# A change to a kernel

A Trainium2 kernel in raw Bass. Each change is traced through the code before it is run; then its result is given, and at the end why.

## The inputs

From the reference program:

~~~python
D_MODEL = 1024
BATCH = 1
SEQ = 256
DEPTH = 4
N_MIXERS = 3
BLOCK = 128
N_BUCKETS = 32
MAX_DISTANCE = 128
N_BIAS_CH = 16
DA_HEADS = 8
DA_QK_DIM = 64
DA_V_DIM = 2 * DA_QK_DIM
SB_HEADS = 16
SB_DIM = D_MODEL // SB_HEADS
SW_Q_HEADS = 16
SW_KV_HEADS = 4
SW_DIM = 64
SW_WINDOW = 128
D_FF = 2752
CONV_W = 3
EPS = 1e-6
NEG = -1e30
N_A = (DEPTH + 2) // 3
N_B = (DEPTH + 1) // 3
N_C = DEPTH // 3
DEPTH_2 = 1
PLE_DIM = 256
D_POOL = 512
POOL_WINDOWS = (2, 4, 8, 16)
N_POOL_GROUPS = len(POOL_WINDOWS)
POOL_GROUP = D_POOL // N_POOL_GROUPS
D_ATTN = D_MODEL - D_POOL
N_HEADS = 8
HEAD_DIM = D_ATTN // N_HEADS
MOBA_BLOCK = 256
MOBA_TOPK = 3
Q_CHUNK = 32
NUM_BUCKETS = 32
D_FF_2 = 2816
CONV_WIDTH = 3
D_IN = D_POOL + 3 * D_ATTN
_drawn_inputs = setup_inputs
def setup_inputs(seed=0):
    out = dict(first_inputs(seed))
    for name, value in second_inputs(seed + 1).items():
        if name != "x":
            out[name + "_2"] = value
    return out
def setup_inputs(seed=0):
    import zlib
    import numpy as np
    out = dict(_drawn_inputs(seed))
    spreads = {}
    factors = {'sw_sinks': 4.085, 'conv_b_2': 5.066}
    for name, (base, spread) in spreads.items():
        noise = np.random.default_rng([zlib.crc32(name.encode()), seed]).standard_normal(out[name].shape)
        drawn = base * np.exp(spread * noise) if base else spread * noise
        out[name] = __import__('jax').numpy.asarray(drawn.astype(out[name].dtype))
    for name, factor in factors.items():
        out[name] = (out[name] * factor).astype(out[name].dtype)
    return out
~~~

## The kernel

This version passes the check below. Parts that the changes do not touch are left out, as marked.

~~~python
from contextlib import ExitStack
import numpy as np
import concourse.bass as bass
import concourse.mybir as mybir
from concourse.alu_op_type import AluOpType as ALU
F32 = mybir.dt.float32
F32R = mybir.dt.float32r
ACT = mybir.ActivationFunctionType
P = 128
S = 256
QB = 128
D = 1024
DT = D // P
FT = 22
RING = 3
STD = DT * 2 * P
DOWN = FT * P
GATE = STD + 2 * 2 * P
NEG = -1e30
EPS = 1e-6
CAUSAL = QB + S
NVEC = 383
PARAM = {}
# ... lines 24 to 28 left out
    PARAM[_name] = _n
    _n += _width
NPAR = _n
STAGES = []
SIZES = []
# ... lines 34 to 46 left out
HALF = P // 2
def lambda_init(layer):
    return 0.8 - 0.6 * float(np.exp(-0.3 * layer))
def build(nc, xT, w_std, w_down, w_gate, params, consts, lam, onehot, tables, pT, out):
    ctx = ExitStack()
    with ctx:
        def sb(name, shape, dt=F32):
            return ctx.enter_context(nc.sbuf_tensor(name, shape, dt))
        def sem(name):
            return ctx.enter_context(nc.semaphore(name))
        w_raw = sb("w_raw", [P, RING, DOWN])
# ... lines 58 to 65 stand in the diff
        cst = sb("cst", [P, 4 * P])
        ident, ones = cst[:, 0:P], cst[:, P:2 * P]
        neg_tri, neg_ones = cst[:, 2 * P:3 * P], cst[:, 3 * P:4 * P]
        proj = sb("proj", [P, 5, S])
        vtok = sb("vtok", [P, 2, S])
        tmp = sb("tmp", [P, 12, S])
        sq = sb("sq", [P, 2, 2 * S])
        acc = sb("acc", [P, 2 * S])
        rstd = sb("rstd", [P, S])
        small = sb("small", [P, 2, 5, 4])
# ... lines 76 to 86 stand in the diff
        tp = banks[5:7]
        ov = banks[7]
        arrived = [sem(f"arrived{s}") for s in range(RING)]
        hi_ready = sem("hi_ready")
        lo_ready = sem("lo_ready")
        half_hi = sem("half_hi")
        half_lo = sem("half_lo")
        used = sem("used")
        bank_free = sem("bank_free")
# ... lines 96 to 108 left out
        rstd_done = sem("rstd_done")
        raw_hi = sem("raw_hi")
        raw_lo = [sem(f"raw_lo{e}") for e in range(2)]
# ... lines 112 to 117 stand in the diff
        h_lo_odd = sem("h_lo_odd")
        conv_init = sem("conv_init")
        conv_part = sem("conv_part")
        gated = sem("gated")
        prod_done = sem("prod_done")
        act_hi_done = sem("act_hi_done")
        act_free = sem("act_free")
# ... lines 125 to 151 left out
        vec_sb = sem("vec_sb")
# ... lines 153 to 160 left out
        vec_dram = nc.dram_tensor("vec_dram", (3, 16, NVEC), F32, kind="Internal")
        def param(name, k=0, width=1):
            at = PARAM[name] + k
            return par[:, bass.ds(at, width)] if not isinstance(at, int) else par[:, at:at + width]
        def gain_of(app, k):
# ... lines 166 to 173 stand in the diff
            if app >= 8:
                return int(k not in ((1, 4), (1, 3, 5))[app - 8])
            return int(k >= 6 or (app % 2 and k % 2))
# ... lines 177 to 179 left out
        first_chunk = [c0 for kind, c0, _ in STAGES if kind in ("da", "sb", "sw", "mix", "up")]
        def slot_of(c0, k):
            return (c0 + k) % RING
# ... lines 183 to 199 left out
        def _(sp):
# ... lines 201 to 204 left out
            source = {STD: w_std, DOWN: w_down, GATE: w_gate}
            seen = {STD: 0, DOWN: 0, GATE: 0}
            def load(c, slot, width, row, wait=True):
                if wait:
                    sp.wait_ge(lo_ready, c - RING + 1)
                sp.dma_start(w_raw[:, slot, 0:width], source[width][row]).then_inc(arrived[slot], 16)
# ... lines 211 to 240 left out
        def _(act):
# ... lines 242 to 251 left out
            def next_split(c0, k, i=None):
                n = c0 + k + RING
                if i is None and n >= CHUNKS:
                    return
                shift = 0 if i is None else i * RING
                act.wait_ge(used, shift + (c0 + k + 1))
                turn = n // RING if i is None else i + n // RING
                split_hi(shift + n, n % RING, SIZES[n], turn)
# ... lines 260 to 349 left out
            for kind, c0, n in STAGES:
# ... lines 351 to 516 left out
                elif kind == "wo":
                    name = f"wo{layer}"
                    last_bank = val_bank[slot_of(c0, 3)]
                    def squared(k):
# ... lines 521 to 529 left out
                        else:
                            act.wait_ge(used, c0 + min(k, 3) + 1)
# ... lines 532 to 535 left out
                        done = act.copy(tmp[:, a:b, :].rearrange("p a b -> p (a b)"), source)
                        if k != 3:
                            done.then_inc(bank_free, 1)
                    def raw(*tiles):
# ... lines 540 to 568 left out
                        rms(SUMS["res_a"][2])
                    next_split(c0, 3)
                    split_h(app)
# ... lines 572 to 608 stand in the diff
                    turns = (n - 1 - RING) // RING
# ... lines 610 to 618 stand in the diff
                    name = f"down{layer}"
                    for k in range(DT):
                        if layer < 4:
# ... lines 622 to 625 left out
                        else:
                            act.wait_ge(used, c0 + k + 1)
                            squares(name, k, pj[slot_of(c0, k)][:, 0:S])
                            act.copy(tmp[:, k, :], pj[slot_of(c0, k)][:, 0:S]).then_inc(bank_free, 1)
                        if k < DT - 1:
                            next_split(c0, k)
                    if layer == 3:
# ... lines 633 to 639 left out
                        prev = "final"
                    elif layer == 4:
                        act.wait_ge(p_in, 16)
                        act.copy(act_hi[:, 0:2, :], u_sb[:, 0:2, :]).then_inc(p_hi, 1)
                        rms(SUMS[name][2])
                        for k in range(DT):
                            act.wait_ge(hf_done, app * DT + k + 1)
                            act.copy(h_hi[:, k, :], x[:, k, :]).then_inc(h_hi_done, 1)
                        next_split(c0, DT - 1)
                    else:
                        prev = name
                        postponed.append((c0, DT - 1))
                    layer += 1
                else:
                    for k in range(n):
                        act.wait_ge(used, c0 + k + 1)
                        act.activation(tmp[:, 2 * k:2 * k + 2, :].rearrange("p a b -> p (a b)"),
                                       pj[slot_of(c0, k)][:, :], ACT.Sigmoid).then_inc(sig_done, 1)
                        next_split(c0, k)
        @block.vector
        def _(dve):
# ... lines 661 to 663 left out
            def split_lo(c, slot, width):
                dve.wait_ge(hi_ready, c + 1)
                dve.tensor_tensor(w_lo[:, slot, 0:width], w_raw[:, slot, 0:width],
                                  w_hi[:, slot, 0:width].bitcast(F32), ALU.subtract).then_inc(lo_ready, 1)
# ... lines 668 to 675 left out
            def next_split(c0, k, i=None):
                n = c0 + k + RING
                if i is None and n >= CHUNKS:
                    return
                split_lo(n if i is None else i * RING + n, n % RING, SIZES[n])
# ... lines 681 to 715 left out
            def scaled_first(c, to, factors):
                dve.wait_ge(used, c + 1)
                for t, factor in enumerate(factors):
                    last = dve.scalar_tensor_tensor(to[:, t, :], pj[c % RING][:, t * S:t * S + S], factor,
# ... lines 720 to 748 left out
            def divide(s_half, slot, sink, base, lam_col=None):
                dve.wait_ge(exp_done, s_half + 1)
                done = 0
                def step(ins):
                    nonlocal done
                    done += 1
                    ins.then_inc(dve_step, 1)
                    dve.wait_ge(dve_step, base + done)
# ... lines 757 to 766 left out
                else:
# ... lines 768 to 772 left out
                    for qb, (a, b) in enumerate(spans):
                        last = dve.scalar_tensor_tensor(prob[:, slot, 0, a:b], prob[:, slot, 0, a:b],
# ... lines 775 to 778 left out
            def add_normed(gain, signal, after=None):
                def scaled(k):
                    dve.scalar_tensor_tensor(tmp[:, k, :], tmp[:, k, :], param(gain, k),
                                             rstd[:, :], ALU.mult, ALU.mult).then_inc(dve_step, 1)
                    steps[0] += 1
                scaled(0)
                for k in range(DT):
# ... lines 786 to 788 left out
                    dve.tensor_tensor(x[:, k, :], x[:, k, :], tmp[:, k, :], ALU.add).then_inc(signal, 1)
# ... lines 790 to 795 left out
            def head_normed(d_half, slot, da_layer):
                dve.wait_ge(head_rstd, d_half * 2 + 2)
                dve.scalar_tensor_tensor(u_sb[:, slot, :], u_sb[:, slot, :], odd[:, 4 + da_layer:5 + da_layer],
                                         u_sb[:, 2 + slot, :], ALU.mult, ALU.mult).then_inc(head_norm, 1)
# ... lines 800 to 811 left out
            def first_layer():
                for c in (1, 2):
                    split_lo(c, c, SIZES[c])
                dve.wait_ge(tab_in, 64)
                lam_sb = proj[:, 2:4, :]
                for l in range(2):
                    for a in range(2):
                        dve.tensor_tensor_reduce(tmp[:, 0, 64 * (2 * l + a):64 * (2 * l + a) + 64],
                                                 lam_sb[:, l, 128 * a:128 * a + 64],
                                                 lam_sb[:, l, 128 * a + 64:128 * a + 128], 1.0, 0.0,
                                                 ALU.mult, ALU.add, odd[:, 2 * l + a:2 * l + a + 1])\
                           .then_inc(lam_dots, 1)
                for t in range(3):
                    dve.wait_ge(vec_psum, t + 1)
                    dve.tensor_copy((sq[0:16, 0, 0:NVEC], sq[0:16, 1, 0:NVEC], acc[0:16, 0:NVEC])[t],
                                    banks[3 + t][0:16, 0:NVEC]).then_inc(vec_sb, 1)
                dve.wait_ge(lam_exp, 1)
                for l in range(2):
                    dve.tensor_tensor(odd[:, 2 * l:2 * l + 1], odd[:, 2 * l + 1:2 * l + 2], odd[:, 2 * l:2 * l + 1],
                                      ALU.subtract).then_inc(dve_step, 1)
                    dve.tensor_scalar(odd[:, 4 + l:5 + l], param("subln", l), 1.0 - lambda_init(3 * l), None,
                                      ALU.mult).then_inc(dve_step, 1)
                    steps[0] += 2
                wait_step()
                for l in range(2):
                    dve.tensor_scalar(odd[:, 2 * l:2 * l + 1], odd[:, 2 * l:2 * l + 1], -lambda_init(3 * l), None,
                                      ALU.add).then_inc(dve_step, 1)
# ... lines 839 to 854 left out
            prev = "x"
            for kind, c0, n in STAGES:
                if kind in ("da", "sb", "sw", "mix"):
# ... lines 858 to 874 left out
                    if kind in ("da", "mix"):
# ... lines 876 to 880 left out
                        def group(i, more):
# ... lines 882 to 892 left out
                            if not more and not da:
                                dve.wait_ge(pool_hi, 4)
                                for g in range(4):
                                    bank = pj[slot_of(g0, g // 2 * 2)]
                                    last = dve.scalar_tensor_tensor(act_lo[:, g, :], bank[:, g % 2 * S:g % 2 * S + S],
# ... lines 898 to 977 left out
                elif kind == "wo":
                    name = f"wo{layer}"
                    def added_to_x(k):
# ... lines 981 to 984 left out
                        else:
                            dve.wait_ge(used, c0 + min(k, 3) + 1)
                        (a, b), _, _ = sum_part(name, k)
                        xk = x[:, a:b, :].rearrange("p a b -> p (a b)")
                        bank = val_bank[slot_of(c0, 3)] if k == 4 else pj[slot_of(c0, k)]
# ... lines 990 to 1008 left out
                    else:
# ... lines 1010 to 1013 left out
                                next_split(c0, 2)
                        add_normed("mix_post", x_ready, behind)
                        normalise(app, SUMS["res_a"][2])
# ... lines 1017 to 1082 stand in the diff
                    for k in range(DT):
                        if layer < 4:
                            dve.wait_ge(used, c0 + k + 1)
                            dve.tensor_tensor(x[:, k, :], pj[slot_of(c0, k)][:, 0:S], x[:, k, :], ALU.add)\
                               .then_inc(x_main, 1)
                            dve.wait_ge(x_main, layer * DT + k + 1)
                            dve.tensor_tensor(x[:, k, :], pj[slot_of(c0, k)][:, S:2 * S], x[:, k, :], ALU.add)\
# ... lines 1090 to 1096 left out
                    if layer == 3:
                        dve.wait_ge(rstd_done, SUMS[name][2] + 1)
                        for k in range(DT):
                            dve.scalar_tensor_tensor(x[:, k, :], x[:, k, :], param("final_norm", k),
                                                     rstd[:, :], ALU.mult, ALU.mult).then_inc(x_ready, 1)
                            sum_behind("final", k)
                        postponed.append((c0, DT - 1))
                        prev = "final"
# ... lines 1105 to 1117 left out
                    else:
                        prev = name
# ... lines 1120 to 1131 left out
        def _(pool):
# ... lines 1133 to 1157 left out
            def step(ins):
                own[0] += 1
                ins.then_inc(pooled, 1)
                pool.wait_ge(pooled, own[0])
# ... lines 1162 to 1167 left out
            for kind, c0, n in STAGES:
                if kind in ("da", "sw", "mix"):
# ... lines 1170 to 1184 left out
                    if kind == "mix":
                        pool.wait_ge(bank_free, RING + c0 + 2)
                        for g, w in enumerate(WINDOWS):
# ... lines 1188 to 1193 left out
                            dst = sq[:, 1, 0:S]
# ... lines 1195 to 1226 left out
                    raw_low(app)
                    low_odd(app, hf)
                    app += 1
# ... lines 1230 to 1240 stand in the diff
                        pool.tensor_tensor(act_lo[rows, j, :], cval[rows, slot, :], act_hi[rows, j, :].bitcast(F32),
                                           ALU.subtract).then_inc(act_free, 1)
                    with pool.Fori(0, n // RING) as i:
# ... lines 1244 to 1247 left out
                    ffn += 1
                elif kind == "down":
                    if layer == 4:
                        pool.dma_start(u_sb[:, 0:2, :], pT).then_inc(p_in, 16)
# ... lines 1252 to 1256 left out
        def _(pe):
            def product(dst, weights, moving, start=True, stop=True, shared=False):
                for k, ((wh, wl), (xh, xl)) in enumerate(zip(weights, moving)):
                    first, last = start and k == 0, stop and k == len(weights) - 1
                    pe.matmul(dst, wh, xh, start=first, stop=False, skip_group_check=shared)
                    pe.matmul(dst, wh, xl, start=False, stop=False, skip_group_check=shared)
                    done = pe.matmul(dst, wl, xh, start=False, stop=last, skip_group_check=shared)
                return done
            def wide_product(bank, weights, moving, start, stop):
                for k, ((wh, wl), (xh, pair)) in enumerate(zip(weights, moving)):
                    pe.matmul(bank[:, 0:S], wl, xh, start=start and k == 0, stop=False, skip_group_check=True)
                    done = pe.matmul(bank[:, :], wh, pair, start=False, stop=stop and k == len(weights) - 1,
                                     skip_group_check=True)
                return done
            def chunk_ready(c):
                pe.wait_ge(lo_ready, c + 1)
                pe.wait_ge(bank_free, c + 1)
            def w_tile(slot, k, width, at):
                a = k * width + at
# ... lines 1276 to 1313 stand in the diff
                    return
                chunk_ready(c)
                outputs(slot, 0, pj[slot][:, 0:S])
                outputs(slot, 1, pj[slot][:, S:2 * S]).then_inc(used, 1)
            def project_half(c, slot, tile):
                if tile == 0:
                    chunk_ready(c)
                done = outputs(slot, tile, pj[slot][:, tile * S:tile * S + S])
                if tile:
                    done.then_inc(used, 1)
            def out_part(c, slot, tile, a, b, dst=None, start=None):
# ... lines 1325 to 1328 left out
                done = product(pj[slot][:, tile * S:tile * S + S] if dst is None else dst,
# ... lines 1330 to 1332 left out
                if tile and b == DT:
                    done.then_inc(used, 1)
                return done
            def project_tokens(slot, at, a, width, blocks=(0, 1)):
                for b in blocks:
                    done = product(pj[slot][:, at + b * width:at + (b + 1) * width],
# ... lines 1339 to 1341 left out
                if blocks[-1] == 1:
                    done.then_inc(used, 1)
# ... lines 1344 to 1346 left out
            def statistic(name):
# ... lines 1348 to 1351 left out
                for j in ((7,) if singles else (3, 4)):
                    _, (a, b), n = sum_part(name, j)
                    pe.wait_ge(sq_ready, parts + j + 1)
                    done = pe.matmul(ov[:, 0:S], ones, sq[:, n, a:b], start=False, stop=j in (7, 4))
                done.then_inc(stat_done, 1)
            def scores(s_half, q_tile, k_tile):
                if not isinstance(s_half, int) or s_half:
                    pe.wait_ge(scores_taken, s_half)
                for m in range(2):
# ... lines 1361 to 1364 left out
                    done = pe.matmul(sc[m][:, QB:CAUSAL], q[:, QB:S], k, start=True, stop=True)
                done.then_inc(scores_done, 1)
            def transposes(s_half, slot, maps):
                pe.wait_ge(probs_done, s_half + 1)
                for m in range(maps):
                    for b in range(3):
                        done = pe.transpose(tp[m][:, b * P:b * P + P], prob[:, slot, m, b * P:b * P + P], ident)
                done.then_inc(trans_done, 1)
            def heads(half, slot, columns):
# ... lines 1374 to 1376 left out
                for m, a in enumerate(columns):
                    to = ov[n * m:n * m + n, :]
                    pe.matmul(to[:, 0:S], vtok[:, 0, a:a + n], probT[:, slot, m, 0:S], start=True, stop=False)
                    done = pe.matmul(to[:, QB:S], vtok[:, 1, a:a + n], probT[:, slot, m, S:CAUSAL],
                                     start=False, stop=True)
                done.then_inc(pv_done, 1)
            def bias_vectors():
                pe.wait_ge(tab_in, 64)
                for t in range(3):
                    a = (0, 2, 0)[t]
                    pe.matmul(banks[3 + t][0:16, 0:NVEC], proj[0:33, 4, 16 * t:16 * t + 16],
                              u_sb[0:33, a:a + 2, :].rearrange("p a b -> p (a b)")[:, 0:NVEC],
                              start=True, stop=True).then_inc(vec_psum, 1)
            pe.wait_ge(consts_in, 16)
            statistic("x")
            half = s_half = d_half = ffn = app = layer = 0
            for kind, c0, n in STAGES:
                if kind in ("da", "mix"):
# ... lines 1395 to 1397 left out
                    for k in range(lead):
                        project(c0 + k, slot_of(c0, k), app, prev if k == 0 else None)
                    project(g0, slot_of(g0, 0), app if lead == 0 else None, prev if c0 else None)
# ... lines 1401 to 1406 left out
                    if c0 == 0:
                        pe.wait_ge(vec_sb, 3)
# ... lines 1409 to 1595 left out
                elif kind == "wo":
# ... lines 1597 to 1614 left out
                    for t, dst in enumerate((pj[slot][:, 0:S], val_bank[slot][:, 0:S])):
                        out_part(c0 + 3, slot, t, 0, DT // 2, dst, start=True)
                        if t == 0:
                            pe.wait_ge(lo_ready, c0 + 3 + 1)
                        done = out_part(c0 + 3, slot, t, DT // 2, DT, dst)
                        if t == 0:
                            done.then_inc(tile6_done, 1)
                    prev = f"wo{layer}"
                    if layer == 4:
                        statistic(prev)
                        prev = "res_a"
# ... lines 1626 to 1637 stand in the diff
                    for k in range((n - 2) // RING * RING + 2, n - 1):
                        up(c0 + k, slot_of(c0, k))
# ... lines 1640 to 1646 stand in the diff
                elif kind == "down":
                    def down(c, slot, a=0, b=FT):
                        if a == 0:
                            chunk_ready(c)
                        weights = [w_tile(slot, k, P, 0) for k in range(a, b)]
                        rows = [slice(0, HALF if layer < 4 and k == FT - 1 else P) for k in range(a, b)]
                        weights = [tuple(w[r, :] for w in pair) for r, pair in zip(rows, weights)]
                        if layer < 4:
                            hidden = [(act_hi[r, k, :], act_both[r, k, :, :].rearrange("p a b -> p (a b)"))
                                      for r, k in zip(rows, range(a, b))]
                            done = wide_product(pj[slot], weights, hidden, a == 0, b == FT)
                        else:
                            hidden = [(act_hi[r, k, :], act_lo[r, k, :]) for r, k in zip(rows, range(a, b))]
                            done = product(pj[slot][:, 0:S], weights, hidden, start=a == 0, stop=b == FT)
                        if b == FT:
                            done.then_inc(used, 1)
                    early = FT - 3
                    pe.wait_ge(act_free, RING + ffn * FT + early)
                    for k in range(2):
                        down(c0 + k, slot_of(c0, k), 0, early)
                    pe.wait_ge(act_free, RING + ffn * FT + FT)
# ... lines 1668 to 1672 left out
                    prev = f"down{layer}"
                    if layer >= 3:
                        statistic(prev)
                        prev = "final"
                    ffn += 1
                    layer += 1
                else:
                    def embedding(k):
                        slot = slot_of(c0, k)
                        chunk_ready(c0 + k)
                        for t in range(2):
                            product(val_bank[k % 3][:, t * S:t * S + S],
                                    [w_tile(slot, DT + f, 2 * P, t * P) for f in range(2)],
# ... lines 1686 to 1689 left out
                    slot0 = slot_of(c0, 0)
                    for k in range(n):
                        slot = slot_of(c0, k)
                        if k > 1:
# ... lines 1694 to 1700 stand in the diff
                        outputs(slot, 1, pj[slot][:, S:2 * S]).then_inc(used, 1)
def _rows(w):
    return w.reshape(-1, P, w.shape[-1]).transpose(1, 0, 2)
# ... lines 1704 to 1709 left out
def _buckets():
    dist = np.arange(NVEC) - 127
# ... lines 1712 to 1716 left out
def kernel(**inputs):
# ... lines 1718 to 1730 left out
    def ffn(up, dn, width):
# ... lines 1732 to 1767 left out
    par = np.zeros((P, NPAR), np.float32)
    def put(name, value, k=0):
# ... lines 1770 to 1777 left out
    for name, source in (("mix_pre", "g_mix_pre_2"), ("mix_post", "g_mix_post_2"),
                         ("ffn_pre", "g_ffn_pre_2"), ("ffn_post", "g_ffn_post_2")):
# ... lines 1780 to 1789 left out
    rows = np.arange(P)
# ... lines 1791 to 1815 left out
~~~

## The check

Each version is built for the chip and then run in the instruction-level simulator with its race detector on. The run must end, and the outputs must be finite and agree with the reference within bounds. A version can fail by a data race, a semaphore race, a deadlock, NaN or inf, wrong values, a read of memory that it has not written, or a refusal by the build. The simulator fills memory that was never written with NaN and refuses most reads of bytes that still belong to an earlier tile. The race detector takes semaphore waits and drains, with what follows from them, as order. Queue order serves between TensorE's matmuls and transposes, except in the row-tile case below; on another engine it does not order a compute instruction's write after an earlier compute instruction's read, whatever the distance. It also counts as data races, when nothing orders them, two engines on one PSUM bank and 32-partition quadrant, reads included; two matmuls from different row tiles of one tiling mode into one bank and quadrant; and two Pool instructions in which different Q7 cores both read or both write the same 16 partitions, the cores being counted from each operand's start partition. A wait on an engine's compute instruction covers its earlier compute instructions. Most reads of SBUF or PSUM bytes last written under another tensor's name are refused, padding included.

## Change 1, to the kernel above

~~~diff
--- before.py
+++ after.py
@@ -58,8 +58,8 @@
         w_hi = sb("w_hi", [P, RING, DOWN], F32R)
         w_lo = sb("w_lo", [P, RING, DOWN], F32R)
         x = sb("x", [P, DT, S])
-        h_hi = sb("h_hi", [P, DT, S], F32R)
-        h_lo = sb("h_lo", [P, DT, S], F32R)
+        h_both = sb("h_both", [P, DT, 2, S], F32R)
+        h_hi, h_lo = h_both[:, :, 0, :], h_both[:, :, 1, :]
         act_both = sb("act_both", [P, FT, 2, S], F32R)
         act_hi, act_lo = act_both[:, :, 0, :], act_both[:, :, 1, :]
         par = sb("par", [P, NPAR])
@@ -76,11 +76,13 @@
         odd = sb("odd", [P, 8])
         wait_mark = sb("wait_mark", [P, 2])
         u_sb = sb("u_sb", [P, 4, S])
+        up_sum = sb("up_sum", [P, RING, 2, S])
         prob = tmp[:, 0:6, :].rearrange("p a b -> p (a b)").rearrange("p (h m c) -> p h m c", h=2, m=2)
         probT = tmp[:, 6:12, :].rearrange("p a b -> p (a b)").rearrange("p (h m c) -> p h m c", h=2, m=2)
         hf = tmp[:, 4:12, :]
         cgate, cval = tmp[:, 0:3, :], tmp[:, 3:6, :]
-        banks = [ctx.enter_context(nc.psum_tensor(f"bank{b}", [P, 2 * S], F32)) for b in range(8)]
+        psum = ctx.enter_context(nc.psum_tensor("psum", [P, 8, 2 * S], F32))
+        banks = [psum[:, b, :] for b in range(8)]
         pj = banks[0:3]
         val_bank = banks[3:6]
         sc = banks[3:5]
@@ -112,6 +114,7 @@
         xg_done = sem("xg_done")
         raw_used = sem("raw_used")
         first_scaled = sem("first_scaled")
+        low_taken = sem("low_taken")
         hf_done = sem("hf_done")
         h_hi_done = sem("h_hi_done")
         h_lo_even = sem("h_lo_even")
@@ -166,8 +169,10 @@
             if app >= 8:
                 return param(("mix_pre", "ffn_pre")[app - 8], k)
             return param(("attn_norm", "ffn_norm")[app % 2], app // 2 * DT + k)
-        def first_scaled_count(ffn, v):
-            return 2 * ffn + v + 1
+        def halves(slot, a):
+            return psum[:, slot:slot + 4:3, a:a + S]
+        def conv_parts(ffn):
+            return ffn * FT * 4
         def raw_count(app, k):
             return (app - 1) * DT + k + 1
         def raw_engine(app, k):
@@ -572,37 +577,39 @@
                     app += 1
                 elif kind == "up":
                     convs = 2 if ffn < 4 else 1
-                    def half_step(j, c, slot):
-                        act.wait_ge(used, c + 1)
-                        act.wait_ge(act_free, j + ffn * FT + 1)
-                        at = j * 8 + PARAM["conv"] + ffn * FT * 8
-                        act.activation(cgate[:, slot, :], pj[slot][:, 0:S], ACT.Identity, bias=par[:, at + 3:at + 4],
-                                       scale=par[:, at + 2:at + 3]).then_inc(conv_init, 2)
-                        next_split(c, 0)
-                        act.wait_ge(bank_free, c + (RING + 1))
-                        act.copy(cval[0:HALF, slot, :], cgate[HALF:P, slot, :])
-                        act.activation(cgate[0:HALF, slot, :], cgate[0:HALF, slot, :], ACT.Silu).then_inc(gated, 1)
-                    def step(j, c, slot, split):
-                        if ffn < 4 and isinstance(j, int) and j == FT - 1:
-                            half_step(j, c, slot)
+                    def is_half(j):
+                        return ffn < 4 and isinstance(j, int) and j == FT - 1
+                    def activate(j, slot):
+                        if is_half(j):
+                            act.wait_ge(conv_part, conv_parts(ffn) + FT * 4)
+                            act.copy(cval[0:HALF, slot, :], cgate[HALF:P, slot, :])
+                            act.activation(cgate[0:HALF, slot, :], cgate[0:HALF, slot, :], ACT.Silu)\
+                               .then_inc(gated, 1)
                             return
+                        act.wait_ge(conv_part, (j * 4 if ffn < 4 else j * 2) + (conv_parts(ffn) + (3 if ffn < 4 else 2)))
+                        act.activation(cgate[:, slot, :], cgate[:, slot, :],
+                                       ACT.Silu if ffn < 4 else ACT.Gelu_apprx_tanh).then_inc(gated, 1)
+                    def step(j, c, slot, split, before=None):
                         n_ = j + ffn * FT
                         act.wait_ge(used, c + 1)
                         act.wait_ge(act_free, n_ + 1)
-                        for v in range(convs):
-                            bank, to = ((pj, cgate), (val_bank, cval))[v]
-                            at = j * 8 + (4 * v + PARAM["conv"] + ffn * FT * 8) if ffn < 4 else j * 4 + PARAM["conv2"]
-                            def col(k_):
-                                return par[:, bass.ds(at + k_, 1)]
-                            source = u_sb[:, v, :] if isinstance(j, int) and j == 0 else bank[slot][:, 0:S]
-                            if isinstance(j, int) and j == 0:
-                                act.wait_ge(first_scaled, first_scaled_count(ffn, v))
-                            act.activation(to[:, slot, :], source, ACT.Identity,
-                                           bias=col(3), scale=col(2)).then_inc(conv_init, 1)
+                        if is_half(j):
+                            act.copy(up_sum[:, slot, 0, :], pj[slot][:, S:2 * S]).then_inc(low_taken, 1)
+                        else:
+                            act.copy(up_sum[:, slot, :, :], halves(slot, S)).then_inc(low_taken, 1)
+                        if before is not None:
+                            activate(*before)
+                        if isinstance(j, int) and j == 0:
+                            act.wait_ge(first_scaled, ffn + 1)
+                        else:
+                            act.wait_ge(bank_free, c + (RING + 1))
+                        at = j * 8 + (PARAM["conv"] + ffn * FT * 8) if ffn < 4 else j * 4 + PARAM["conv2"]
+                        for v in range(1 if is_half(j) else convs):
+                            act.activation((cgate, cval)[v][:, slot, :], up_sum[:, slot, v, :], ACT.Identity,
+                                           bias=par[:, bass.ds(at + (4 * v + 3), 1)],
+                                           scale=par[:, bass.ds(at + (4 * v + 2), 1)])\
+                               .then_inc(conv_init, 2 if is_half(j) else 1)
                         split()
-                        act.wait_ge(conv_part, (j * 3 + (ffn * FT * 3 + 3)) if ffn < 4 else (j * 2 + (4 * FT * 3 + 2)))
-                        act.activation(cgate[:, slot, :], cgate[:, slot, :],
-                                       ACT.Silu if ffn < 4 else ACT.Gelu_apprx_tanh).then_inc(gated, 1)
                     for low in (h_lo_even, h_lo_odd):
                         act.wait_ge(low, (app - 1) * (DT // 2) + 1)
                     step(0, c0, slot_of(c0, 0), lambda: next_split(c0, 0))
@@ -610,9 +617,10 @@
                     with act.Fori(0, turns) as i:
                         for k in range(1, RING + 1):
                             step(i * RING + k, i * RING + (c0 + k), slot_of(c0, k),
-                                 lambda: next_split(c0, k, i))
+                                 lambda: next_split(c0, k, i), (i * RING + (k - 1), slot_of(c0, k - 1)))
                     for j in range(turns * RING + 1, n):
-                        step(j, c0 + j, slot_of(c0, j), lambda: next_split(c0, j))
+                        step(j, c0 + j, slot_of(c0, j), lambda: next_split(c0, j), (j - 1, slot_of(c0, j - 1)))
+                    activate(n - 1, slot_of(c0, n - 1))
                     ffn += 1
                 elif kind == "down":
                     load_tables(EXP_AND_LN)
@@ -1017,66 +1025,57 @@
                         next_split(c0, 3)
                     app += 1
                 elif kind == "up":
-                    def half_step(j, c, slot):
-                        at = j * 8 + PARAM["conv"] + ffn * FT * 8
-                        dve.wait_ge(conv_init, (j + ffn * FT) * 2 + 2)
-                        dve.scalar_tensor_tensor(cgate[:, slot, 1:S], pj[slot][:, 0:S - 1], par[:, at + 1:at + 2],
-                                                 cgate[:, slot, 1:S], ALU.mult, ALU.add).then_inc(conv_part, 3)
-                        dve.wait_ge(conv_part, (j + ffn * FT) * 3 + 3)
-                        dve.scalar_tensor_tensor(cgate[:, slot, 2:S], pj[slot][:, 0:S - 2], par[:, at:at + 1],
-                                                 cgate[:, slot, 2:S], ALU.mult, ALU.add).then_inc(bank_free, 1)
-                        next_split(c, 0)
-                        dve.wait_ge(gated, j + ffn * FT + 1)
-                        dve.tensor_tensor(cval[0:HALF, slot, :], cgate[0:HALF, slot, :], cval[0:HALF, slot, :],
-                                          ALU.mult).then_inc(prod_done, 1)
+                    convs = 2 if ffn < 4 else 1
                     def step(j, c, slot, split):
-                        if ffn < 4 and isinstance(j, int) and j == FT - 1:
-                            half_step(j, c, slot)
-                            return
+                        half_tile = ffn < 4 and isinstance(j, int) and j == FT - 1
+                        first = isinstance(j, int) and j == 0
                         n_ = j + ffn * FT
-                        convs = 2 if ffn < 4 else 1
                         at = j * 8 + (PARAM["conv"] + ffn * FT * 8) if ffn < 4 else j * 4 + PARAM["conv2"]
                         init = j * 2 + ffn * FT * 2 if ffn < 4 else j + 4 * FT * 2
-                        part = j * 3 + ffn * FT * 3 if ffn < 4 else j * 2 + 4 * FT * 3
-                        first = isinstance(j, int) and j == 0
+                        part = j * 4 + conv_parts(ffn) if ffn < 4 else j * 2 + conv_parts(ffn)
+                        dve.wait_ge(low_taken, n_ + 1)
+                        if half_tile:
+                            dve.tensor_tensor(up_sum[:, slot, 0, :], pj[slot][:, 0:S], up_sum[:, slot, 0, :], ALU.add)\
+                               .then_inc(bank_free, 1)
+                        else:
+                            dve.tensor_tensor(up_sum[:, slot, :, :], halves(slot, 0), up_sum[:, slot, :, :], ALU.add)\
+                               .then_inc(bank_free, 1)
                         if first:
-                            dve.wait_ge(used, c + 1)
-                            for v, bank in enumerate((pj, val_bank)):
-                                dve.tensor_tensor(u_sb[:, v, :], bank[slot][:, 0:S], rstd[:, :],
-                                                  ALU.mult).then_inc(first_scaled, 1)
-                        def source(v):
-                            return u_sb[:, v, :] if first else (pj, val_bank)[v][slot][:, 0:S]
+                            dve.wait_ge(bank_free, c + (RING + 1))
+                            dve.tensor_tensor(up_sum[:, slot, :, :], up_sum[:, slot, :, :],
+                                              rstd[:, :].unsqueeze(1).broadcast_to([P, 2, S]), ALU.mult)\
+                               .then_inc(first_scaled, 1)
+                        split()
                         def tap(v, lag):
                             to = (cgate, cval)[v]
                             return dve.scalar_tensor_tensor(
-                                to[:, slot, lag:S], source(v)[:, 0:S - lag],
+                                to[:, slot, lag:S], up_sum[:, slot, v, 0:S - lag],
                                 par[:, bass.ds(at + (4 * v + 2 - lag), 1)], to[:, slot, lag:S],
                                 ALU.mult, ALU.add)
+                        if half_tile:
+                            dve.wait_ge(conv_init, init + 2)
+                            tap(0, 1).then_inc(conv_part, 2)
+                            dve.wait_ge(conv_part, part + 2)
+                            tap(0, 2).then_inc(conv_part, 2)
+                            return
                         for v in range(convs):
                             dve.wait_ge(conv_init, init + (v + 1))
                             tap(v, 1).then_inc(conv_part, 1)
-                        dve.wait_ge(conv_part, part + 1)
-                        tap(0, 2).then_inc(conv_part, 1)
-                        if convs == 2:
-                            dve.wait_ge(conv_part, part + 2)
-                            tap(1, 2).then_inc(bank_free, 1)
-                        split()
-                        dve.wait_ge(gated, n_ + 1)
-                        if convs == 2:
-                            dve.wait_ge(bank_free, c + (RING + 1))
-                            dve.tensor_tensor(cval[:, slot, :], cgate[:, slot, :], cval[:, slot, :],
-                                              ALU.mult).then_inc(prod_done, 1)
-                        else:
-                            dve.tensor_tensor(cval[:, slot, :], source(1), cgate[:, slot, :],
-                                              ALU.mult).then_inc(bank_free, 1)
-                    step(0, c0, slot_of(c0, 0), lambda: next_split(c0, 0))
+                        for v in range(convs):
+                            dve.wait_ge(conv_part, part + (v + 1))
+                            tap(v, 2).then_inc(conv_part, 1)
+                    def split_two_ahead(j, i=None):
+                        n_ = c0 + j + 2
+                        split_lo(n_ if i is None else i * RING + n_, n_ % RING, SIZES[n_])
+                    step(0, c0, slot_of(c0, 0), lambda: None)
                     turns = (n - 1 - RING) // RING
                     with dve.Fori(0, turns) as i:
                         for k in range(1, RING + 1):
                             step(i * RING + k, i * RING + (c0 + k), slot_of(c0, k),
-                                 lambda: next_split(c0, k, i))
+                                 lambda: split_two_ahead(k, i))
                     for j in range(turns * RING + 1, n):
-                        step(j, c0 + j, slot_of(c0, j), lambda: next_split(c0, j))
+                        step(j, c0 + j, slot_of(c0, j), lambda: split_two_ahead(j))
+                    split_two_ahead(n)
                     ffn += 1
                 elif kind == "down":
                     name = f"down{layer}"
@@ -1230,11 +1229,14 @@
                 elif kind == "up":
                     def split_act(j, c, slot):
                         n_ = j + ffn * FT
+                        rows = slice(0, HALF if ffn < 4 and isinstance(j, int) and j == FT - 1 else P)
+                        pool.wait_ge(gated, n_ + 1)
                         if ffn < 4:
-                            pool.wait_ge(prod_done, n_ + 1)
-                        else:
-                            pool.wait_ge(bank_free, c + (RING + 1))
-                        rows = slice(0, HALF if ffn < 4 and isinstance(j, int) and j == FT - 1 else P)
+                            pool.wait_ge(conv_part, j * 4 + (conv_parts(ffn) + 4))
+                        value = cval[rows, slot, :] if ffn < 4 else up_sum[:, slot, 1, :]
+                        pool.tensor_tensor(cval[rows, slot, :], cgate[rows, slot, :], value, ALU.mult)\
+                            .then_inc(prod_done, 1)
+                        pool.wait_ge(prod_done, n_ + 1)
                         pool.tensor_copy(act_hi[:, bass.ds(j, 1), :].squeeze(1) if not isinstance(j, int) else
                                          act_hi[rows, j, :], cval[rows, slot, :]).then_inc(act_hi_done, 1)
                         pool.wait_ge(act_hi_done, n_ + 1)
@@ -1276,38 +1278,46 @@
                 return w_hi[:, slot, a:a + P], w_lo[:, slot, a:a + P]
             def h_tile(k, a=0, b=S):
                 return h_hi[:, k, a:b], h_lo[:, k, a:b]
+            def h_wide(k):
+                return h_hi[:, k, :], h_both[:, k, :, :].rearrange("p a b -> p (a b)")
+            def wide_outputs(slot, tile, bank):
+                return wide_product(bank, [w_tile(slot, k, 2 * P, tile * P) for k in range(DT)],
+                                    [h_wide(k) for k in range(DT)], True, True)
             def outputs(slot, tile, dst):
                 return product(dst, [w_tile(slot, k, 2 * P, tile * P) for k in range(DT)],
                                [h_tile(k) for k in range(DT)])
-            def first_outputs(app, sums, shared=True, raw=None):
+            def first_outputs(app, sums, shared=True, raw=None, wide=False):
                 for k in range(DT):
                     if raw is None:
                         pe.wait_ge(h_hi_done, app * DT + k + 1)
                     else:
                         pe.wait_ge(raw_hi, raw_count(app, k))
                     for n, (dst, operands) in enumerate(sums):
-                        (wh, wl), (xh, xl), swap = operands(k)
+                        (wh, wl), (xh, xl) = operands(k)
+                        if wide:
+                            pe.matmul(dst[:, 0:S], wl, xh, start=k == 0, stop=False, skip_group_check=True)
+                            continue
                         for w in (wh, wl):
-                            a, b = (xh, w) if swap else (w, xh)
-                            pe.matmul(dst, a, b, start=k == 0 and w is wh and (n == 0 or not shared),
+                            pe.matmul(dst, w, xh, start=k == 0 and w is wh and (n == 0 or not shared),
                                       stop=False, skip_group_check=shared)
                     if raw is None:
                         pe.wait_ge(h_lo_odd if k % 2 else h_lo_even, app * (DT // 2) + k // 2 + 1)
                     else:
                         pe.wait_ge(raw_lo[raw_engine(app, k)], raw_lo_count(app, k))
                     for n, (dst, operands) in enumerate(sums):
-                        (wh, wl), (xh, xl), swap = operands(k)
-                        a, b = (xl, wh) if swap else (wh, xl)
-                        done = pe.matmul(dst, a, b, start=False, stop=k == DT - 1, skip_group_check=shared)
+                        (wh, wl), (xh, xl) = operands(k)
+                        done = pe.matmul(dst, wh, xl, start=False, stop=k == DT - 1,
+                                         skip_group_check=shared or wide)
                     if raw is not None and k < DT - 1:
                         done.then_inc(raw_used, 1)
                     if raw is not None and k == (1 if raw[0:2] in ("wo", "do") else 5):
                         statistic(raw)
                 return done
-            def pair(c, slot, dsts, app, shared=True, raw=None):
+            def pair(c, slot, dsts, app, shared=True, raw=None, wide=False):
                 chunk_ready(c)
-                first_outputs(app, [(dst, lambda k, t=t: (w_tile(slot, k, 2 * P, t * P), h_tile(k), False))
-                                    for t, dst in enumerate(dsts)], shared, raw).then_inc(used, 1)
+                of = h_wide if wide else h_tile
+                first_outputs(app, [(dst, lambda k, t=t: (w_tile(slot, k, 2 * P, t * P), of(k)))
+                                    for t, dst in enumerate(dsts)], shared, raw, wide).then_inc(used, 1)
             def project(c, slot, app=None, raw=None):
                 if app is not None:
                     pair(c, slot, (pj[slot][:, 0:S], pj[slot][:, S:2 * S]), app, raw=raw)
@@ -1626,12 +1636,12 @@
                 elif kind == "up":
                     def up(c, slot):
                         chunk_ready(c)
-                        outputs(slot, 0, pj[slot][:, 0:S])
-                        outputs(slot, 1, val_bank[slot][:, 0:S]).then_inc(used, 1)
+                        wide_outputs(slot, 0, pj[slot])
+                        wide_outputs(slot, 1, val_bank[slot]).then_inc(used, 1)
                     slot0 = slot_of(c0, 0)
-                    pair(c0, slot0, (pj[slot0][:, 0:S], val_bank[slot0][:, 0:S]), app, shared=False, raw=prev)
+                    pair(c0, slot0, (pj[slot0], val_bank[slot0]), app, shared=False, raw=prev, wide=True)
                     slot1 = slot_of(c0, 1)
-                    pair(c0 + 1, slot1, (pj[slot1][:, 0:S], val_bank[slot1][:, 0:S]), app, shared=False)
+                    pair(c0 + 1, slot1, (pj[slot1], val_bank[slot1]), app, shared=False, wide=True)
                     with pe.Fori(0, (n - 2) // RING) as i:
                         for k in range(RING):
                             up(i * RING + (c0 + 2 + k), slot_of(c0, 2 + k))
@@ -1640,7 +1650,7 @@
                     if layer < 4:
                         chunk_ready(c0 + n - 1)
                         slot = slot_of(c0, n - 1)
-                        outputs(slot, 0, pj[slot][:, 0:S]).then_inc(used, 1)
+                        wide_outputs(slot, 0, pj[slot]).then_inc(used, 1)
                     else:
                         up(c0 + n - 1, slot_of(c0, n - 1))
                     app += 1
@@ -1694,7 +1704,7 @@
                             embedding(k)
                         if k == 0:
                             first_outputs(app, [(pj[slot][:, t * S:t * S + S],
-                                                 lambda k_, t=t: (w_tile(slot0, k_, 2 * P, t * P), h_tile(k_), False))
+                                                 lambda k_, t=t: (w_tile(slot0, k_, 2 * P, t * P), h_tile(k_)))
                                                 for t in range(2)]).then_inc(used, 1)
                             continue
                         outputs(slot, 0, pj[slot][:, 0:S])
~~~

### Trace

1. Hunks in order.
   - `h_hi`, `h_lo` become views of `h_both` [P,8,2,256].
   - `up_sum` [P,3,2,256] is new in SBUF. One `psum` tensor replaces eight bank tensors.
   - Semaphore `low_taken`; helpers `halves`, `conv_parts`.
   - ACT `up`: copies the low halves to `up_sum`, starts the convolutions from it, and activates one tile late.
   - DVE `up`: adds the high halves, scales tile 0, runs the taps, and splits two chunks ahead.
   - Pool: takes over the product.
   - PE: `up` uses 512-column products; `swap` is dropped.
   - Last hunk: the gate call loses its third tuple element.

2. PSUM views. `psum[:, slot:slot + 4:3, a:a + S]` gives banks 0 and 3, 1 and 4, or 2 and 5, which are `pj[slot]` and `val_bank[slot]`. The tensor is 8×2048 = 16384 bytes per partition, exactly PSUM. DVE's add has one PSUM input and one SBUF input, which the Trainium skill's PSUM page permits.

3. Does the wide first product accumulate correctly? For k=0, `pe.matmul(dst[:, 0:S], wl, xh, start=k == 0` clears the bank's bits and writes columns 0–255. Then `pe.matmul(dst, wh, xl, start=False` has the 512-column pair as `xl`: it adds on 0–255 and overwrites on 256–511, whose bits are clear. The low products therefore land at S:2S and are added back by DVE. Each tile has its own bank, so the starts do not clear each other. The pair is read only after both the hi and lo waits. This closes.

4. ACT/DVE handshake at j=0, ffn=0. ACT waits `used`, copies S:2S, and raises `low_taken` to 1. DVE waits for 1, adds, raises `bank_free`, waits for it, scales by `rstd`, and raises `first_scaled` to 1. ACT waits `ffn + 1` = 1, starts both convolutions, and `conv_init` becomes 2. DVE's taps wait for 1 and 2. `rstd` comes from ACT's earlier work, which the `low_taken` wait covers.

5. Middle trip, j=7. ACT copies tile 7, then `activate(6)` waits `conv_part` 6·4+3 = 27. DVE reaches 27 with `tap(0, 2)` of tile 6, which needs only ACT's tile 6 starts, already issued. DVE then takes tile 7's add after `low_taken` 8. ACT waits for that add before tile 7's starts. No cycle.

6. Last trip, j=21, ffn<4. The half tile raises `conv_init` by 2 and `conv_part` by 2 twice, ending at 88. ACT's `activate(n - 1, …)` waits for 88; Pool waits 84+4 = 88. ffn 4 begins at `conv_parts(4)` = 352 and adds two per tile; ACT waits j·2+354. Counts match.

7. Are weight splits lost? DVE's step 0 splits nothing; steps 1 to 21 split c0+3 to c0+23; `split_two_ahead(n)` splits c0+24. The former code split c0+3 to c0+24 as well. ACT makes the hi part of c0+j+2 in its step j-1, ahead of `low_taken` for j, so DVE's `hi_ready` wait is met. Loop trips give i·3+c0+k+2 with a matching slot, and the sizes inside the loop are all of the `up` stage.

8. Reuse of `up_sum` and `cgate`. ACT's copy waits `act_free` n_+1, which Pool raises after the subtract of tile n_-3. Pool waited `gated`, and for ffn<4 all four `conv_part` counts. All taps, starts and products on that slot are therefore complete. In ffn 4 Pool itself reads `up_sum[:, slot, 1, :]`, and its `act_free` increment covers that read.

9. Pool operands are all SBUF. The half tile's rows 0–63 start at partition 0 in every operand, so the cores agree. `prod_done` is waited on before `cval` is copied, and `act_hi_done` before the subtract. Closes.

10. Does the new SBUF tensor fit? Bytes per partition:
    - `w_raw`, `w_hi`, `w_lo`: 3 × (3·2816·4 = 33792) = 101376.
    - `x` 8192, `h_both` 16384 (109568, then 125952).
    - `act_both` 22·2·256·4 = 45056 (171008).
    - `cst` 2048, `proj` 5120, `vtok` 2048 (180224).
    - `tmp` 12288, `sq` 4096, `acc` 2048, `rstd` 1024 (199680).
    - `small` 160, `odd` 32, `wait_mark` 8, `u_sb` 4096 (203976).
    - `up_sum` 3·2·256·4 = 6144 (210120).

    `prob`, `probT`, `hf`, `cgate` and `cval` are views of `tmp`.

11. `par` is still to be added. Its width table is left out, but the indices bound it from below. `conv` reaches 3·176+21·8+3 = 699, so 700 columns. `conv2` reaches 87, so 88. `attn_norm` and `ffn_norm` have 32 each. `final_norm`, `mix_pre`, `mix_post`, `ffn_pre` and `ffn_post` have 8 each, and `subln` has 2. That is at least 894 columns, 3576 bytes.

12. The total is at least 213696 bytes. The Trainium skill's SBUF page gives 224 KiB active and 16 KiB reserved for DMA descriptors, leaving about 208 KiB, or 212992 bytes. The excess is at least 704 bytes. Before the change the same sum was about 207552, below the limit by some 5 KiB, which agrees with that version building. The kernel uses `pool.dma_start(u_sb[:, 0:2, :], pT)`, a Pool-queue DMA, whose descriptors need that reserve. `h_both` replaces two tensors byte for byte and the PSUM change frees no SBUF, so nothing offsets the 6144 bytes.

13. Could hidden lines raise the limit? The lines that create the core object are left out; a smaller reserve set there would admit the allocation. Nothing printed shows one.

14. Forecast. Semaphore counts, bank ownership and arithmetic trace clean. The remaining fault is space: `up_sum` takes the allocations past the usable partition size, and this would be met at build, before any instruction runs. The doubt lies in the exact reserve. The expected outcome is a refusal by the build for lack of SBUF.

Verdict before the run: the build refuses it (chance of passing: 33 in 100).

### Result

The version was refused by the build.

~~~text
AssertionError: ran out of SBUF while allocating tensor up_sum (dt.float32[128, 3, 2, 256]); need 6144B, have 4832B (base=224512, top=229344)
  line 1823, in kernel: build(nc, *args, out)
  line 79, in build: up_sum = sb("up_sum", [P, RING, 2, S])
  line 54, in sb: return ctx.enter_context(nc.sbuf_tensor(name, shape, dt))
~~~

## Trying a fix

Steps 10 to 12 found this shortage: `up_sum` needs 6144 bytes and 4832 remain, so 1312 are missing. The repair can place it in storage idle during `up`: the six tiles `tmp[:, 6:12, :]` have that size, but `hf` must be read out first.

~~~diff
--- before.py
+++ after.py
@@ -77,5 +77,5 @@
         wait_mark = sb("wait_mark", [P, 2])
         u_sb = sb("u_sb", [P, 4, S])
-        up_sum = sb("up_sum", [P, RING, 2, S])
+        up_sum = tmp[:, 6:12, :].rearrange("p (r v) s -> p r v s", v=2)
         prob = tmp[:, 0:6, :].rearrange("p a b -> p (a b)").rearrange("p (h m c) -> p h m c", h=2, m=2)
         probT = tmp[:, 6:12, :].rearrange("p a b -> p (a b)").rearrange("p (h m c) -> p h m c", h=2, m=2)
@@ -612,5 +612,5 @@
                         split()
                     for low in (h_lo_even, h_lo_odd):
-                        act.wait_ge(low, (app - 1) * (DT // 2) + 1)
+                        act.wait_ge(low, app * (DT // 2))
                     step(0, c0, slot_of(c0, 0), lambda: next_split(c0, 0))
                     turns = (n - 1 - RING) // RING
~~~

The view allocates nothing, and `cgate` and `cval` use tiles 0 to 5. The two waits now cover all eight low parts, hence the readers of `hf`, before ACT writes `up_sum`. These lows likely precede `up` on their engines, so no cycle is expected. The down stage's `used` follows all `act_free` counts, protecting later reuse. A hidden reader of `tmp`, or another fault that the build refusal hid, remains the risk. Chance of passing: 77 in 100.

The patched version passed the check.

The run confirms that the view cures the shortage and that its sharing with `tmp` passes; it was not run on a chip. The waits may order more than `step(0)` needs. It writes slot `c0 % RING`, and slot s covers only tiles 2s+2 and 2s+3 of `hf`, so all eight lows are needed only where that slot is 2; the values of `c0` stand in left-out lines. The later steps follow `used` of `c0 + 1`, after all lows. The new waits were not tested alone. That the lows precede `up`, and who reads `hf`, were guesses at left-out lines.

## Why change 1 failed

The deciding rule is the allocator's: each `sb` tensor needs its own bytes in every SBUF partition, whatever its lifetime, while a view such as `cgate` needs none. Before the change the first tile's scaled products stood in `u_sb`, already allocated, and the later taps read PSUM, so nothing further was needed. `h_both` replaced equal bytes and `psum` freed no SBUF.

The trace in hindsight. Steps 10 to 12 decided it: their lower bound puts the excess at 704 bytes or more, and the message's figures allow that. The reserve left open in step 13 is still not printed, but top=229344 with base=224512 agrees with 16384 reserved and 208128 used, 576 above the 207552 that the trace counts before `up_sum`. Step 11 rested on a lower bound because the width table is left out. The limit of 212992 in step 12 is slightly high, since the top lies 32 bytes below 224 KiB (229376), which only adds to the excess. The closures of steps 3 to 9 were not run on the refused version. The patched version passed with the same counts and products, but with `up_sum` in `tmp` and longer waits before tile 0.

To carry over. When a change adds an SBUF tensor to a kernel that nearly fills the partition, sum all allocations in bytes, bound left-out widths from the indices used, and compare with 224 KiB less the 16 KiB descriptor reserve.
